# A change to a kernel

A Trainium2 kernel in raw Bass. Each change is traced through the code before it is run; then its result is given, and at the end why.

## The inputs

From the reference program:

~~~python
D_MODEL = 1024
BATCH = 1
SEQ = 256
DEPTH = 1
MEM_LEN = 256
HEAD_DIM = 64
MIX_WIDTH = D_MODEL
DA_WIDTH = MIX_WIDTH // 2
SB_WIDTH = MIX_WIDTH - DA_WIDTH
DA_HEADS = DA_WIDTH // (2 * HEAD_DIM)
DA_V = 2 * HEAD_DIM
SB_HEADS = SB_WIDTH // HEAD_DIM
DA_Q_COLS = DA_HEADS * 2 * HEAD_DIM
DA_K_COLS = DA_HEADS * 2 * HEAD_DIM
DA_V_COLS = DA_HEADS * DA_V
SB_COLS = SB_HEADS * HEAD_DIM
IN_COLS = DA_Q_COLS + DA_K_COLS + DA_V_COLS + 3 * SB_COLS
ROT_DIM = HEAD_DIM // 4
ROPE_THETA = 500000.0
X_HEADS = 4
X_HEAD_DIM = D_MODEL // X_HEADS
D_FF = 4 * D_MODEL
Q_BLOCK = 128
EPS = 1e-6
ROPE_THETA_2 = 10000.0
NORM_EPS = 1e-6
NEG = -1e30
NSA_HEADS = 12
NSA_KV_GROUPS = 3
NSA_HPG = NSA_HEADS // NSA_KV_GROUPS
CMP_BLOCK = 32
CMP_STRIDE = 16
CMP_HIDDEN = 256
SLC_BLOCK = 64
SLC_TOPK = 16
WIN_SIZE = 512
SLC_Q_BLOCK = 64
WIN_Q_BLOCK = 128
DIL_PAIRS = ((128, 1), (512, 4), (2048, 16))
DIL_GROUPS = len(DIL_PAIRS)
DIL_HPG = 4
DIL_HEADS = DIL_GROUPS * DIL_HPG
def setup_inputs(seed=0):
    out = dict(first_inputs(seed))
    for name, value in second_inputs(seed + 1).items():
        if name != "x":
            out[name + "_2"] = value
    return out
def setup_inputs(seed=0):
    import zlib
    import numpy as np
    out = dict(_drawn_inputs(seed))
    spreads = {}
    factors = {'lambda_k1': 3.127,
     'lambda_q2': 3.306,
     'g_subln': 4.834,
     'g_cross': 8.0,
     'g_mem': 8.0,
     'g_mlp': 3.211,
     'norm1_g_2': 7.557,
     'q_norm_a_2': 8.0,
     'k_norm_cmp_2': 8.0,
     'k_norm_slc_2': 8.0,
     'k_norm_win_2': 8.0,
     'cmp_k_pos_2': 5.913,
     'q_norm_b_2': 8.0,
     'k_norm_b_2': 8.0,
     'norm2_g_2': 8.825,
     'cmp_v_pos_2': 6.064}
    for name, (base, spread) in spreads.items():
        noise = np.random.default_rng([zlib.crc32(name.encode()), seed]).standard_normal(out[name].shape)
        drawn = base * np.exp(spread * noise) if base else spread * noise
        out[name] = __import__('jax').numpy.asarray(drawn.astype(out[name].dtype))
    for name, factor in factors.items():
        out[name] = (out[name] * factor).astype(out[name].dtype)
    return out
~~~

## The kernel

This version passes the check below. Parts that the changes do not touch are left out, as marked.

~~~python
import math
from contextlib import ExitStack
import numpy as np
import concourse.bass as bass
from concourse import mybir
D = 1024
S = 256
P = 128
NT = S // P
KT = D // P
HD = 64
EPS = 1e-6
# ... lines 13 to 20 left out
C_ID, C_TRI, C_ONE = 0, 128, 256
# ... lines 22 to 28 left out
def constants():
# ... lines 30 to 49 left out
    for g, (win, dil) in enumerate(DIL):
# ... lines 51 to 56 left out
def build(nc, a, out):
# ... lines 58 to 60 left out
    with ctx:
# ... lines 62 to 67 left out
        LO = [sb(f"w_lo{i}", [P, 4096], f32r) for i in range(2)]
        XH = [sb(f"x_hi{i}", [P, 2048], f32r) for i in range(2)]
        XL = [sb(f"x_lo{i}", [P, 2048], f32r) for i in range(2)]
        xn = sb("xn", [P, NT, D])
        h = sb("h", [P, NT, D])
        gbuf = [sb(f"gain{i}", [P, D]) for i in range(2)]
        cst = sb("cst", [P, C_SMALL])
        mbf = sb("mbf", [P, P + C_ALL - C_SMALL], bf16)
        AR = sb("arena", [P, 16712])
        ST = sb("small", [P, 1710])
        posi = sb("posi", [P, NT], i32)
        PS = ctx.enter_context(nc.psum_tensor("ps", [P, 4096], f32))
        st_at = [0]
        def small(n):
            st_at[0] += n
            assert st_at[0] <= 1710, st_at[0]
            return ST[:, st_at[0] - n:st_at[0]]
        def bank(b, n=1):
            return PS[:, 512 * b:512 * (b + n)]
        ident = cst[:, C_ID:C_ID + P]
        tri = cst[:, C_TRI:C_TRI + P]
        negones = cst[:, C_ONE:C_ONE + P]
        identb = mbf[:, 0:P]
        def maskb(col, n):
            return mbf[:, P + col - C_SMALL:P + col - C_SMALL + n]
        u_qa, u_ka, u_va, u_vs = (AR[:, 1024 * i:1024 * i + 1024].rearrange("p (t c) -> p t c", t=NT)
                                  for i in range(4))
        qaT, kaT, qsT, ksT = (AR[:, 4096 + 1024 * i:5120 + 1024 * i] for i in range(4))
        kmT = AR[:, 8192:10240]
        vm = AR[:, 10240:12288].rearrange("p (t c) -> p t c", t=NT)
        memx = vm
        pr1 = [AR[:, 12288 + 512 * i:12800 + 512 * i] for i in range(4)]
        sbz = [AR[:, 0:768], AR[:, 14336:15104]]
        sba = [AR[:, 768:1536], AR[:, 15104:15872]]
        comb1 = AR[:, 15872:16384]
        sq1 = AR[:, 12288:13312]
        qxT = AR[:, 0:2048]
        u2 = AR[:, 0:2 * GM].rearrange("p (t c) -> p t c", t=NT)
        qT = AR[:, 8520:10056]
        kT = AR[:, 10056:11592]
        qbT = AR[:, 11592:13128]
        kbT = AR[:, 13128:14664]
        kdup = [AR[:, 11592:12360], AR[:, 12360:13128]]
# ... lines 111 to 116 stand in the diff
        ta = AR[:, 14664:16200]
        act_q = AR[:, 14664:15688]
        comb2 = gbuf[1][:, 0:256]
        g45 = AR[:, 8520:9544]
        sq_junk = AR[:, 14664:15688]
        sqb = xn[:, :, :].rearrange("p t c -> p (t c)")[:, 0:1536]
        eps = small(1)
        marks = small(40)
        ss_n, y0_n, nr_n = small(14), small(14), small(14)
        t_nr1, t_nr2 = small(48), small(48)
        rstd_n = small(14)
        r45 = small(2)
        rB, diag = AR[:, 15688:15944], AR[:, 15944:16200]
        den, nmx = small(160), small(160)
        coef = small(4)
        lamv = AR[:, 14848:15104]
        lamp = AR[:, 15104:15232]
        lams = small(2)
        lame = small(2)
        nlam = small(1)
        gsub = small(128)
        ss_s, y0_s, rs_s = small(8), small(8), small(8)
        posf = small(2)
        ang = small(32)
        rn = small(32)
        scs = small(32)
        rp = AR[:, 14336:14848]
        gq = small(6 * 64)
        T1, T2 = gbuf[1][:, 256:384], gbuf[1][:, 384:512]
        ss_h, y0_h, rs_h = small(24), small(24), small(24)
        pe2 = small(32)
        vecs = small(128)
        w2sb = sb("w2sb", [P, 2, 2, 64])
        sgn = small(72)
        smax = small(24)
        cden = small(24)
        dl = [small(24) for _ in range(4)]
        d8 = [small(8) for _ in range(3)]
        cwork = gbuf[0][:, :]
# ... lines 156 to 163 stand in the diff
        x_loaded, mem_loaded, cst_loaded = sem("x_loaded"), sem("mem_loaded"), sem("cst_loaded")
        msk_loaded, misc_loaded = sem("msk_loaded"), sem("misc_loaded")
        gain_loaded = [sem(f"gain_loaded{i}") for i in range(7)]
        out_stored = sem("out_stored")
        hi_done = sem("hi_done")
        lo_done = sem("lo_done")
        lo_first = sem("lo_first")
        w1_loaded = sem("w1_loaded")
        raw_used = sem("raw_used")
        strip_done = sem("strip_done")
        evac_done = sem("evac_done")
        tb_done = sem("tb_done")
        tb_hi = sem("tb_hi")
        tb_evac = sem("tb_evac")
        xn_ready = sem("xn_ready")
        norm_sq = sem("norm_sq")
        norm_used = sem("norm_used")
        src_ready = sem("src_ready")
        masks_ready = sem("masks_ready")
        rope_arg = sem("rope_arg")
        rope_sin = sem("rope_sin")
        lam_arg, lam_exp = sem("lam_arg"), sem("lam_exp")
        qk_ready = sem("qk_ready")
        sc_done = sem("sc_done")
        mx_done = sem("mx_done")
        ex_done = sem("ex_done")
        tr_done = sem("tr_done")
        pt_done = sem("pt_done")
        pv_done = sem("pv_done")
        post_done = sem("post_done")
        sub_sq, sub_y0 = sem("sub_sq"), sem("sub_y0")
        z_done, z_ln = sem("z_done"), sem("z_ln")
        z_sp, z_cum, z_at, z_pv = sem("z_sp"), sem("z_cum"), sem("z_at"), sem("z_pv")
        up_evac = sem("up_evac")
        sq_ready = sem("sq_ready")
        a_hi, a_lo = sem("a_hi"), sem("a_lo")
        hn_sq, hn_ss, hn_y0, hn_done = sem("hn_sq"), sem("hn_ss"), sem("hn_y0"), sem("hn_done")
        at_ready, ge_arg, ge_exp, hid_ready = (sem("at_ready"), sem("ge_arg"), sem("ge_exp"),
                                               sem("hid_ready"))
        kc_ss, kc_y0, kc_ready = sem("kc_ss"), sem("kc_y0"), sem("kc_ready")
        sg_arg, sg_exp = sem("sg_arg"), sem("sg_exp")
        cs_arg, cs_exp, pc_ready = sem("cs_arg"), sem("cs_exp"), sem("pc_ready")
# ... lines 206 to 213 left out
        dve_step = sem("dve_step")
# ... lines 215 to 239 left out
        for c, mode in enumerate(("tok", "tok", "tok", "T", "T", "tok")):
            col_strip(a["w_in"], 512 * c, 512, mode, 0)
        for c in range(4):
            col_strip(a["w_xkv"], 512 * c, 512, "T" if c < 2 else "tok", 1)
        for c in range(2):
            row_strip([(a["w_out"], 512 * c), (a["w_out"], 512 * c + 256)], 0, 4 * c, c == 0, c == 1)
        for c in range(2):
            col_strip(a["w_xq"], 512 * c, 512, "T", 1)
# ... lines 248 to 251 left out
        IN2 = len(strips)
# ... lines 253 to 270 left out
        W1_PARTS = [(kT.rearrange("p (k n) -> p k n", n=256), "cmp_k_w1_2", 8, 6),
# ... lines 272 to 274 left out
                    (AR[:, 16200:16712].rearrange("p (k n) -> p k n", n=256), "cmp_v_w1_2", 12, 2),
                    (xn[:, 1, 512:1024].rearrange("p (k n) -> p k n", n=256), "cmp_v_w1_2", 14, 2)]
        half_of = {}
        for n, (_, _, s) in enumerate(halves):
# ... lines 279 to 282 left out
        for s, d in enumerate(strips):
            if d["mode"] in ("tok", "T"):
                d["pair"] = 2 * (turn % 2) if not 6 <= s <= 9 else 2 * (s == 7)
                turn += 1
                banks = [d["pair"], d["pair"] + 1]
# ... lines 288 to 292 left out
            if d["mode"] in ("tok", "T") or d["last"]:
# ... lines 294 to 297 left out
        BANKED = [s for s, d in enumerate(strips) if d.get("last")]
        GAIN_OF = {11: 2, 15: 3, IN2 + 16: 6}
        def yb_bank(b):
            return 4 + (TB_Y2 + 4 + b) % 4
# ... lines 302 to 307 left out
        for t, hs in [(0, (0, 1)), (0, (2, 3)), (1, (0,)), (1, (1,)), (1, (2,)), (1, (3,))]:
            w = P * (t + 1)
            segs = []
            for hh in hs:
                for c in range(2):
                    r = slice(64 * c, 64 * c + 64)
                    segs.append(dict(
                        row=64 * c, qk=[(qaT[r, 256 * hh + P * t:256 * hh + P * t + P], kaT[r, 256 * hh:256 * hh + w])],
                        mask=[(w - P, maskb(C_CAUS, P))],
                        v=[u_va[:, k, P * hh:P * hh + P] for k in range(t + 1)], vw=P))
            units.append(dict(kind="diff", t=t, hs=hs, w=w, segs=segs, pr=pr1))
        U_X = len(units)
        for t in range(NT):
            for pair in range(2):
                segs = []
                for hh in (2 * pair, 2 * pair + 1):
                    segs.append(dict(
                        row=0, qk=[(qxT[:, 256 * k + P * t:256 * k + P * t + P], kmT[:, 256 * k:256 * k + 256])
                            for k in (2 * hh, 2 * hh + 1)],
                        mask=[], v=[vm[:, k, 256 * hh:256 * hh + 256] for k in range(NT)], vw=256))
                units.append(dict(kind="cross", t=t, hs=(2 * pair, 2 * pair + 1), w=256, segs=segs, pr=pr1))
        U_A = len(units)
        for t in range(NT):
            w = P * (t + 1)
            n = 4 if t == 0 else 2
            for u in range(12 // n):
                hs = tuple(range(n * u, n * u + n))
                segs = []
                for hh in hs:
                    r = slice(64 * (hh % 2), 64 * (hh % 2) + 64)
                    g = hh // 4
                    segs.append(dict(
                        row=r.start, qk=[(qbT[r, 256 * (hh // 2) + P * t:256 * (hh // 2) + P * t + P],
                             kbT[r, 256 * (hh // 2):256 * (hh // 2) + w])],
                        mask=[(0, maskb(C_DIL + 384 * g + P * t, w))],
                        v=[u2[:, k, VB + 64 * hh:VB + 64 * hh + 64] for k in range(t + 1)], vw=64))
                units.append(dict(kind="dil", t=t, hs=hs, w=w, segs=segs, pr=pr2))
        U_N = len(units)
        for t in range(NT):
            w = P * (t + 1)
            for u in range(6 if t == 0 else 12):
                hs = (2 * u, 2 * u + 1) if t == 0 else (u,)
                segs = []
                for hh in hs:
                    r = slice(64 * (hh % 2), 64 * (hh % 2) + 64)
                    g = hh // 4
                    for b, vcol in ((0, VS), (1, VW)):
                        kc = 768 * b + 256 * g
                        segs.append(dict(
                            row=r.start, qk=[(qT[r, 256 * (hh // 2) + P * t:256 * (hh // 2) + P * t + P], kT[r, kc:kc + w])],
# ... lines 358 to 360 left out
        NU = len(units)
# ... lines 362 to 379 left out
        def _(sp):
# ... lines 381 to 384 left out
            for n, name in enumerate(("lambda_q1", "lambda_q2", "lambda_k1", "lambda_k2")):
                misc.append((lamv[:, 64 * n:64 * n + 64], a[name][0].partition_broadcast(P)))
            misc.append((gsub, a["g_subln"][0].partition_broadcast(P)))
            for n, name in enumerate(("q_norm_a_2", "k_norm_slc_2", "k_norm_win_2", "q_norm_b_2",
                                      "k_norm_b_2", "k_norm_cmp_2")):
                misc.append((gq[:, 64 * n:64 * n + 64], a[name][0].partition_broadcast(P)))
            for n, name in enumerate(("cmp_k_pos_2", "cmp_v_pos_2")):
                misc.append((vecs[16 * n:16 * n + 16, :], a[name][0].rearrange("(t q) d -> t (q d)", q=2)))
            for n, name in enumerate(("cmp_k_w2_2", "cmp_v_w2_2")):
# ... lines 394 to 396 left out
            for n, (src, size, s) in enumerate(halves):
                if n in W1_AT:
                    sp.wait_ge(norm_used, 4)
                    sp.wait_ge(tb_done, 32)
                    for dst, kv, k0, nk in W1_PARTS[2 * W1_AT.index(n):2 * W1_AT.index(n) + 2]:
                        src1 = a[kv][0].rearrange("(k p) n -> p k n", p=P)[:, k0:k0 + nk, :]
# ... lines 403 to 409 left out
                if n >= 3:
# ... lines 411 to 416 left out
                    elif n - 3 == RAW_W1:
                        sp.wait_ge(raw_used, 1)
# ... lines 419 to 425 left out
                if n == 4:
                    sp.dma_start(AR[:, 0:C_ALL - C_SMALL], a["cst"][:, C_SMALL:C_ALL]).then_inc(msk_loaded, 16)
# ... lines 428 to 430 left out
            for b in range(4):
                t, c = b // 2, slice(512 * (b % 2), 512 * (b % 2) + 512)
# ... lines 433 to 436 left out
        def _(pool):
            for s in range(NS):
# ... lines 439 to 451 left out
                for q, n in enumerate(half_of[s]):
# ... lines 453 to 455 left out
                    for i, (c0, c1) in enumerate(parts):
# ... lines 457 to 463 left out
        def _(act):
            chain = [0]
            def link(ins):
                chain[0] += 1
                ins.then_inc(act_step, 1)
                act.wait_ge(act_step, chain[0])
            def norm_stats(i, src):
                if i == 1:
                    act.wait_ge(norm_used, i)
                junk = AR[:, 4096:5120] if i == 0 else sq_junk
# ... lines 474 to 476 left out
                c = slice(2 * i, 2 * i + 2)
# ... lines 478 to 480 left out
            def hi(s, part=None):
# ... lines 482 to 485 left out
                for q, n in enumerate(half_of[s]):
# ... lines 487 to 492 left out
            tb = [0]
            fill = [0]
            def fill_hi():
                buf, done = FILLS[fill[0]]
                act.wait_ge(strip_done, done)
                for b in range(4):
                    t, kh = b // 2, b % 2
                    act.wait_ge(tb_done, tb[0] + 1)
                    dst = XH[buf][:, 1024 * kh:1024 * kh + 1024].rearrange("p (k u) -> p k u", u=S)
                    src = bank(4 + tb[0] % 4).rearrange("p (k u) -> p k u", u=P)
                    nc.scalar.activation(dst[:, :, P * t:P * t + P], src, ACT.Copy).then_inc(tb_hi, 1)
                    tb[0] += 1
                fill[0] += 1
            def exps(n):
# ... lines 507 to 512 left out
                for i in range(last + 1):
                    c = slice(u["w"] * i, u["w"] * i + u["w"])
# ... lines 515 to 528 left out
            act.wait_ge(tb_done, 4)
# ... lines 530 to 537 left out
            tb[0] += 4
# ... lines 539 to 545 left out
            for half in range(2):
                if half == 0:
                    hi(9, 0)
                js = (2 * half, 2 * half + 1)
# ... lines 550 to 558 left out
                if half == 0:
# ... lines 560 to 563 left out
                for j in (2 * half, 2 * half + 1):
# ... lines 565 to 568 left out
                hi(10 + half)
# ... lines 570 to 585 left out
            def mlp(base, a0, abuf, before):
                for i in range(2, 16):
                    hi(base + i)
                    for j in range(8):
                        if up_strip(0, j) == i - 2:
                            act.wait_ge(sq_ready, a0 + j + 1)
                            act.wait_ge(strip_done, down_strip(base, j - 2) + 1 if j >= 2 else before)
                            c = slice(1024 * (j % 2), 1024 * (j % 2) + 1024)
# ... lines 594 to 639 left out
            for n in range(U_A, NU):
# ... lines 641 to 651 left out
            tb[0] = TB_Y2
# ... lines 653 to 667 left out
        def _(dve):
# ... lines 669 to 672 left out
            def link(ins):
                chain[0] += 1
                ins.then_inc(dve_step, 1)
                dve.wait_ge(dve_step, chain[0])
# ... lines 677 to 692 left out
            tb = [0]
            fill = [0]
# ... lines 695 to 706 left out
            def fill_lo():
                buf, done = FILLS[fill[0]]
                dve.wait_ge(strip_done, done)
                for b in range(4):
                    t, kh = b // 2, b % 2
                    dve.wait_ge(tb_hi, 4 * fill[0] + b + 1)
                    c = slice(1024 * kh, 1024 * kh + 1024)
                    dst = XL[buf][:, c].rearrange("p (k u) -> p k u", u=S)[:, :, P * t:P * t + P]
                    sub = XH[buf][:, c].bitcast(f32).rearrange("p (k u) -> p k u", u=S)[:, :, P * t:P * t + P]
                    src = bank(4 + tb[0] % 4).rearrange("p (k u) -> p k u", u=P)
                    V.tensor_tensor(dst, src, sub, ALU.subtract).then_inc(tb_evac, 1)
                    tb[0] += 1
                fill[0] += 1
            def tb_take(fn, last=None):
                dve.wait_ge(tb_done, tb[0] + 1)
                fn(bank(4 + tb[0] % 4)).then_inc(tb_evac, 1)
                tb[0] += 1
                dve.wait_ge(tb_evac, tb[0])
            def evac(s, dst, scale=None, rows=None, rb=False):
                d = strips[s]
                dve.wait_ge(strip_done, s + 1)
                src = bank(d["pair"], 2)
# ... lines 729 to 746 left out
            def residual(s, gain):
                r = BANKED.index(s)
                for b in range(4):
                    t, c = b // 2, slice(512 * (b % 2), 512 * (b % 2) + 512)
# ... lines 751 to 765 left out
            def broadcast_rstd(i, dst):
                for t in range(NT):
                    x = V.tensor_scalar(diag[:, P * t:P * t + P], ident, rstd_n[:, 2 * i + t:2 * i + t + 1], None,
# ... lines 769 to 778 left out
            for b in range(4):
                t, c = b // 2, slice(512 * (b % 2), 512 * (b % 2) + 512)
# ... lines 781 to 788 left out
            V.tensor_copy(mbf[:, P:], AR[:, 0:C_ALL - C_SMALL]).then_inc(masks_ready, 1)
            V.tensor_copy(identb, ident).then_inc(masks_ready, 1)
# ... lines 791 to 835 left out
            for x, dst, scale in ((0, qaT, 0.125), (1, kaT, 1.0)):
                for b in range(2):
                    tb_take(lambda src: V.tensor_scalar(dst[:, 512 * b:512 * b + 512], src, scale, None, ALU.mult))
# ... lines 839 to 875 left out
            dve.wait_ge(tb_done, 8)
# ... lines 877 to 891 left out
            for half in range(2):
                for j in (2 * half, 2 * half + 1):
# ... lines 894 to 896 left out
                if half == 0:
                    sub_norm()
                evac(8 + half, vm[:, :, 512 * half:512 * half + 512])
# ... lines 900 to 925 left out
            def activate(j, done, a0, abuf, i=None):
# ... lines 927 to 937 left out
                c = slice(1024 * (j % 2), 1024 * (j % 2) + 1024)
# ... lines 939 to 986 left out
                link(V.tensor_tensor(va, va, vb, ALU.add))
                dve.wait_ge(hn_y0, i + 1)
                newton(rs_h[:, 0:2 * heads], ss_h[:, 0:2 * heads], y0_h[:, 0:2 * heads], HD)
                r = bc(rs_h[:, 0:2 * heads].rearrange("p (t m) -> p t m", t=NT).unsqueeze(3), [P, NT, heads, HD])
                for o in outs:
                    link(V.tensor_tensor(o, va, r, ALU.mult))
                signal(hn_done, 1)
            def u2_evac(c):
                evac(IN2 + c, u2[:, :, 512 * c:512 * c + strips[IN2 + c]["w"]], rows=r45)
            def dup_views(buf):
                v = buf.rearrange("p (t g d c) -> p t g d c", t=NT, g=3, d=2)
                return [v[:, :, :, 0, :], v[:, :, :, 1, :]]
            u2_evac(0)
            u2_evac(1)
            x = u2[:, :, QA:QA + 768].rearrange("p t (m c) -> p t m c", c=HD)
            head_norm(0, QA, 12, 0, [x])
            u2_evac(2)
            for kv, col in ((0, KC), (1, VC)):
                for o in dup_views(cdup[:, 768 * kv:768 * kv + 768]):
                    link(V.tensor_copy(o, u2[:, :, col:col + 192].rearrange("p t (g c) -> p t g c", g=3)))
            signal(at_ready, 1)
            u2_evac(3)
            gv = sgn.rearrange("p (t c) -> p t c", t=NT)
            V.tensor_scalar(gv, u2[:, :, GA:GA + 36], -80.0, None, ALU.max).then_inc(sg_arg, 1)
            tb_take(lambda src: V.tensor_copy(pe2, src[:, 0:32]))
            for b in range(3):
                dve.wait_ge(tb_done, tb[0] + 1)
                src = bank(4 + tb[0] % 4)
                link(V.tensor_copy(kc2[0:64, 512 * b:512 * b + 512], src[0:64, :]))
                V.tensor_copy(kc2[64:128, 512 * b:512 * b + 512].rearrange("p (g u) -> p g u", u=S)[:, :, 0:S - 1],
                              src[64:128, :].rearrange("p (g u) -> p g u", u=S)[:, :, 1:S]).then_inc(tb_evac, 1)
                tb[0] += 1
                dve.wait_ge(tb_evac, tb[0])
            for kv in range(2):
                at = AT[:, 720 * kv:720 * kv + 720].rearrange("p (y g c) -> p y g c", y=16, g=3)
                src = kc2[:, 768 * kv:768 * kv + 768].rearrange("p (g c y z) -> p y g c z", g=3, y=8, z=2)
                for th in range(2):
                    pe = pe2[:, 16 * kv + 8 * th:16 * kv + 8 * th + 8]
                    link(V.tensor_tensor(at[:, 8 * th:8 * th + 8], src[:, :, :, th:th + CMP_N, 0],
                                         bc(pe.unsqueeze(2).unsqueeze(2), [P, 8, 3, CMP_N]), ALU.add))
            signal(at_ready, 1)
            for b in range(3):
                tb_take(lambda src: V.tensor_scalar(qT[:, 512 * b:512 * b + 512], src, 0.125, None, ALU.mult))
# ... lines 1030 to 1036 stand in the diff
            V.tensor_scalar(hu, hg, -2.0 * math.sqrt(2.0 / math.pi), 80.0, ALU.mult, ALU.min).then_inc(ge_arg, 1)
            dve.wait_ge(ge_exp, 1)
            link(V.tensor_scalar(hu, hu, 1.0, None, ALU.add))
            link(V.reciprocal(hu, hu))
            V.tensor_tensor(hx, hx, hu, ALU.mult).then_inc(hid_ready, 1)
            u2_evac(5)
# ... lines 1043 to 1051 stand in the diff
            link(V.tensor_tensor(kt_, kcn, kcn, ALU.mult))
            V.tensor_reduce(ss_h[0:15, 0:3], kt_.rearrange("p (g c) -> p g c", g=3), AX.X, ALU.add).then_inc(kc_ss, 1)
            for b in range(3):
                tb_take(lambda src: V.tensor_copy(kT[:, 512 * b:512 * b + 512], src))
            dve.wait_ge(kc_y0, 1)
            newton(rs_h[0:15, 0:3], ss_h[0:15, 0:3], y0_h[0:15, 0:3], HD)
            k3 = kcn.rearrange("p (g c) -> p g c", g=3)
            link(V.tensor_tensor(k3, k3, bc(rs_h[0:15, 0:3].unsqueeze(2), [15, 3, HD]), ALU.mult))
            link(V.tensor_tensor(k3, k3, bc(gq[0:15, 320:384].unsqueeze(1), [15, 3, HD]), ALU.mult))
            kd = kcd.rearrange("p (g d c) -> p g d c", g=3, d=2)
            t3 = kt_.rearrange("p (g c) -> p g c", g=3)
            cc, sn = cst[0:15, C_KCC:C_KCC + 32], cst[0:15, C_KCS:C_KCS + 32]
            for z in range(2):
                mine, other = k3[:, :, 32 * z:32 * z + 32], k3[:, :, 32 - 32 * z:64 - 32 * z]
                link(V.tensor_tensor(t3[:, :, 0:32], mine, bc(cc.unsqueeze(1), [15, 3, 32]), ALU.mult))
                link(V.tensor_tensor(t3[:, :, 32:64], other, bc(sn.unsqueeze(1), [15, 3, 32]), ALU.mult))
                for d in range(2):
                    link(V.tensor_tensor(kd[:, :, d, 32 * z:32 * z + 32], t3[:, :, 0:32], t3[:, :, 32:64],
                                         ALU.add if z else ALU.subtract))
            signal(kc_ready, 1)
# ... lines 1072 to 1078 stand in the diff
            dve.wait_ge(sg_exp, 1)
            link(V.tensor_scalar(sgn, sgn, 1.0, None, ALU.add))
            link(V.reciprocal(sgn, sgn))
            s4 = scb[:, :].rearrange("p (t m c) -> p t m c", t=NT, m=12)
            s3 = scb[:, :].rearrange("p (s c) -> p s c", c=CMP_N)
            cma = cst[:, C_CMA:C_CMA + 30].rearrange("p (t c) -> p t c", t=NT)
            cmm = cst[:, C_CMM:C_CMM + 30].rearrange("p (t c) -> p t c", t=NT)
            tb_take(lambda src: V.tensor_tensor(
                s4, src[:, 0:384].rearrange("p (t m c) -> p t m c", t=NT, m=12)[:, :, :, 0:15],
                bc(cma.unsqueeze(2), [P, NT, 12, CMP_N]), ALU.add))
            link(V.tensor_reduce(smax, s3, AX.X, ALU.max))
            V.tensor_tensor(s3, s3, bc(smax.unsqueeze(2), [P, 24, CMP_N]), ALU.subtract).then_inc(cs_arg, 1)
            link(V.memset(pc, 0.0))
            dve.wait_ge(cs_exp, 1)
            link(V.tensor_reduce(cden, s3, AX.X, ALU.add))
            link(V.reciprocal(cden, cden))
            g4 = sgn.rearrange("p (t m b) -> p t m b", t=NT, b=3)
            c3 = cden.rearrange("p (t m) -> p t m", t=NT)
            link(V.tensor_tensor(c3, c3, g4[:, :, :, 0], ALU.mult))
            link(V.tensor_tensor(s4, s4, bc(cmm.unsqueeze(2), [P, NT, 12, CMP_N]), ALU.mult))
            V.tensor_tensor(pc.rearrange("p (s c) -> p s c", c=32)[:, :, 0:15], s3,
                            bc(cden.unsqueeze(2), [P, 24, CMP_N]), ALU.mult).then_inc(pc_ready, 1)
            u2_evac(8)
            tb_take(lambda src: V.tensor_copy(pcT[:, 0:512], src))
            tb_take(lambda src: V.tensor_copy(pcT[:, 512:768], src[:, 0:256]))
            signal(pc_ready, 1)
            for b in range(3):
                t, c = divmod(512 * b, 768)
                if c + 512 <= 768:
                    tb_take(lambda src: V.tensor_copy(xn[:, t, c:c + 512], src))
                else:
                    dve.wait_ge(tb_done, tb[0] + 1)
                    src = bank(4 + tb[0] % 4)
                    link(V.tensor_copy(xn[:, t, c:768], src[:, 0:768 - c]))
                    V.tensor_copy(xn[:, t + 1, 0:c + 512 - 768], src[:, 768 - c:512]).then_inc(tb_evac, 1)
                    tb[0] += 1
                    dve.wait_ge(tb_evac, tb[0])
            for b in range(3):
                tb_take(lambda src: V.tensor_scalar(qbT[:, 512 * b:512 * b + 512], src, 0.125, None, ALU.mult))
            for b in range(3):
                tb_take(lambda src: V.tensor_copy(kbT[:, 512 * b:512 * b + 512], src))
            def post_nsa(n, u):
                k = len(u["segs"])
# ... lines 1122 to 1140 left out
            def gate_evac(g):
                s = IN2 + 9 + g
                dve.wait_ge(strip_done, s + 1)
                src = bank(strips[s]["pair"], 2).rearrange("p (t c) -> p t c", t=NT)
# ... lines 1145 to 1165 left out
            def hook2(i):
# ... lines 1167 to 1175 left out
                if i == NU:
# ... lines 1177 to 1180 left out
            unit_loop(U_A, NU, lambda n, u: (post_nsa if u["kind"] == "nsa" else post_dil)(n, u), hook2)
# ... lines 1182 to 1184 left out
            for b in range(4):
                t, n = b // 2, b % 2
                bank_wait(3, b)
                c = slice(512 * n, 512 * n + 512)
# ... lines 1189 to 1201 left out
        def _(pe):
            T = nc.tensor
            tb = [0]
# ... lines 1205 to 1209 left out
            def switch_rows(last):
                row_n[0] += 1
                last.then_inc(row_step, 1)
                pe.wait_ge(row_step, row_n[0])
            def three(dst, xh, xl, wh, wl, start, stop, w_stationary):
                pairs = [(xh, wh), (xh, wl), (xl, wh)] if not w_stationary else [(xh, wh), (xl, wh), (xh, wl)]
                for i, (x, w) in enumerate(pairs):
                    l, r = (w, x) if w_stationary else (x, w)
                    last = T.matmul(dst, l, r, start=start and i == 0, stop=stop and i == 2)
# ... lines 1219 to 1224 left out
            def strip(s, first=0, last=None, fill_waits={}, i=None):
# ... lines 1226 to 1244 left out
                b0 = 4 + 2 * (d["j"] % 2) if m == "up" else d.get("pair", 0)
                for n_step, (o, k) in enumerate(steps[first:last]):
                    if n_step in fill_waits:
                        pe.wait_ge(tb_evac, fill_waits[n_step])
# ... lines 1249 to 1259 left out
                    elif m in ("T", "up"):
# ... lines 1261 to 1279 left out
            def tb_bank():
                n = tb[0]
                if n >= 4:
                    pe.wait_ge(tb_evac, n - 3)
                tb[0] += 1
                return bank(4 + n % 4)
            def fill(k, posts={}):
                for b in range(4):
                    if b in posts:
                        pe.wait_ge(post_done, posts[b])
                    t, kh = b // 2, b % 2
                    pe.wait_ge(xn_ready, 4 * fills[0] + b + 1)
                    dst = tb_bank()
                    for q in range(4):
                        c = P * (4 * kh + q)
                        last = T.transpose(dst[:, P * q:P * q + P], xn[:, t, c:c + P], ident)
                    last.then_inc(tb_done, 1)
                fills[0] += 1
            def broadcast_rstd(dst):
                bcasts[0] += 1
                pe.wait_ge(diag_ready, 2 * bcasts[0])
                T.matmul(dst[:, 0:S], negones, diag, start=True, stop=True).then_inc(rb_done, 1)
            def head_T(src, n_pairs):
                for b in range(n_pairs // 2):
                    dst = tb_bank()
                    for q in range(4):
                        pair, t = 2 * b + q // 2, q % 2
                        last = T.transpose(dst[:, P * q:P * q + P], src(pair, t), ident)
                    last.then_inc(tb_done, 1)
            def unit_loop(n0, n1, hook):
                for i in range(n0, n1 + 2):
                    if i < n1:
# ... lines 1312 to 1315 left out
                        for si, sg in sorted(enumerate(u["segs"]), key=lambda e: e[1]["row"]):
                            if rows is not None and sg["row"] != rows:
# ... lines 1318 to 1322 left out
                            rows = sg["row"]
                            dst = bank(4 + i % 2)[:, u["w"] * si:u["w"] * si + u["w"]]
                            nq = len(sg["qk"])
                            for x, (q, k) in enumerate(sg["qk"]):
                                last = T.matmul(dst, q, k, start=x == 0, stop=x == nq - 1 and not sg["mask"])
                            for c, m in sg["mask"]:
                                last = T.matmul(dst[:, c:c + m.shape[1]], identb, m, start=False, stop=True)
# ... lines 1330 to 1332 left out
                    if n0 <= i - 1 < n1:
# ... lines 1334 to 1336 left out
                        for q in range(4):
                            last = T.transpose(bank(6)[:, P * q:P * q + P],
                                               units[i - 1]["pr"][(i - 1) % 2][:, P * q:P * q + P], ident)
                        last.then_inc(tr_done, 1)
                    if i - 2 >= n0:
# ... lines 1342 to 1348 left out
                        for si, sg in enumerate(u["segs"]):
                            for k in range(nk):
                                c = u["w"] * si + P * k
                                last = T.matmul(bank(7)[:, sg["vw"] * si:sg["vw"] * si + sg["vw"]],
                                                pt[:, c:c + P], sg["v"][k], start=k == 0, stop=k == nk - 1)
                        last.then_inc(pv_done, 1)
            def row_strips(s):
                strip(s, fill_waits={0: tb[0] - 3, 8: tb[0] - 1})
                pe.wait_ge(tb_evac, tb[0])
                strip(s + 1)
            def mlp_products(s0, s1):
                strip(s0)
                broadcast_rstd(bank(0))
                strip(s0 + 1)
                pe.wait_ge(rb_taken, bcasts[0])
                strip(s0 + 2)
                with pe.Fori(0, MLP_TURNS) as i:
                    for s in range(s0 + 3, s0 + 7):
                        strip(s, i=i)
                ups[0] += 2 * (MLP_TURNS - 1)
                a_n[0] += 2 * (MLP_TURNS - 1)
                strip(s1 - 1)
            pe.wait_ge(cst_loaded, 16)
            fill(0)
            strip(0, fill_waits={0: tb[0] - 2, 8: tb[0]})
            strip(1)
            strip(2)
            strip(3)
            broadcast_rstd(bank(4))
            pe.wait_ge(rb_taken, 1)
            fill(1)
            pe.wait_ge(qk_ready, 2)
            for u in (u_qa, u_ka):
                head_T(lambda pair, t: u[:, t, P * pair:P * pair + P], 4)
            strip(4)
            strip(5)
            pe.wait_ge(masks_ready, 2)
            pe.wait_ge(tb_evac, tb[0])
            pe.wait_ge(evac_done, strips[2]["evac"])
            def hook1(i):
                strip(6 + i // 4, 8 * (i % 4), 8 * (i % 4) + 8)
            unit_loop(0, U_X, hook1)
            def z_scores(j):
# ... lines 1392 to 1394 left out
                for hh in range(2):
                    if hh:
                        switch_rows(last)
                    r = slice(64 * hh, 64 * hh + 64)
                    for kt in range(2):
                        w = S - P * kt
                        c = 512 * kt + w * hh
                        T.matmul(b[:, c:c + w], ksT[r, S * j + P * kt:S * j + P * kt + P],
                                 qsT[r, S * j + P * kt:S * j + S], start=hh == 0, stop=True, skip_group_check=True)
                        last = T.matmul(b[:, c:c + P], identb, maskb(C_STR, P), start=False, stop=True,
                                        skip_group_check=True)
                last.then_inc(z_done, 1)
            def z_sums(j):
                pe.wait_ge(z_sp, j + 1)
                b, sp = bank(4 + 2 * (j % 2), 2), sbz[j % 2]
                for hh in range(2):
                    T.matmul(b[:, S * hh:S * hh + S], tri, sp[:, S * hh:S * hh + S], start=False, stop=True,
                             skip_group_check=True)
                    T.matmul(b[:, S * hh + P:S * hh + S], negones, sp[:, 512 + P * hh:512 + P * hh + P],
                             start=False, stop=True, skip_group_check=True)
                    last = T.matmul(b[:, 512 + P * hh:512 + P * hh + P], tri, sp[:, 512 + P * hh:512 + P * hh + P],
                                    start=False, stop=True, skip_group_check=True)
                last.then_inc(z_cum, 1)
            def z_out(j):
                pe.wait_ge(z_at, j + 1)
                w = sba[j % 2]
                for hh in range(2):
                    c = 64 * (2 * j + hh)
                    T.matmul(bank(2)[:, c:c + 64], w[:, S * hh:S * hh + P], u_vs[:, 0, c:c + 64], start=True, stop=True)
                    T.matmul(bank(3)[:, c:c + 64], w[:, S * hh + P:S * hh + S], u_vs[:, 0, c:c + 64],
                             start=True, stop=False)
                    last = T.matmul(bank(3)[:, c:c + 64], w[:, 512 + P * hh:512 + P * hh + P],
# ... lines 1427 to 1429 left out
            for half in range(2):
                z_scores(2 * half)
                z_scores(2 * half + 1)
                strip(8 + half, 0, 12)
                z_sums(2 * half)
                z_sums(2 * half + 1)
                strip(8 + half, 12)
                pe.wait_ge(evac_done, strips[7]["evac"])
                z_out(2 * half)
                z_out(2 * half + 1)
            fill(2)
            row_strips(10)
            fill(3)
            pe.wait_ge(tb_evac, tb[0])
            strip(12)
            broadcast_rstd(bank(7))
            strip(13)
            pe.wait_ge(evac_done, strips[13]["evac"])
            unit_loop(U_X, U_A, lambda i: None)
            fill(4, {3: U_A})
            row_strips(14)
            fill(5)
            pe.wait_ge(tb_evac, tb[0])
            mlp_products(MLP1, IN2)
            pe.wait_ge(up_evac, 8)
            fill(6)
            strip(IN2, fill_waits={0: tb[0] - 2, 8: tb[0]})
            for c in range(1, 4):
                strip(IN2 + c)
            dst = tb_bank()
            pe.wait_ge(misc_loaded, 16 * 16)
            T.transpose(dst[:, 0:32], vecs[0:32, :], ident[0:32, 0:32]).then_inc(tb_done, 1)
            pe.wait_ge(at_ready, 1)
            cd = [cdup[:, 768 * i:768 * i + 768].rearrange("p (t g c) -> p t g c", t=NT, g=3) for i in range(2)]
            head_T(lambda pair, t: cd[pair // 3][:, t, pair % 3, :], 6)
            pe.wait_ge(hn_done, 1)
            head_T(lambda pair, t: u2[:, t, QA + P * pair:QA + P * pair + P], 6)
            strip(IN2 + 4)
            pe.wait_ge(at_ready, 2)
            dst = tb_bank()
            pe.wait_ge(w1_loaded, 16 * len(W1_PARTS))
            raw_wait(pe, RAW_W1)
# ... lines 1472 to 1488 stand in the diff
                for g in range(3):
                    for i in range(1 if kv == 0 else 4):
                        o = dst[32 * i:32 * i + 15, 256 * kv + 64 * g:256 * kv + 64 * g + 64]
                        for half in range(2):
                            c = 90 * kv + 45 * half + 15 * g
                            last = T.matmul(o, hx[:, c:c + 15], w2sb[:, kv, half, :], start=half == 0, stop=half == 1)
            last.then_inc(tb_done, 1)
            pe.wait_ge(hn_done, 3)
            kd = [b.rearrange("p (t g c) -> p t g c", t=NT, g=3) for b in kdup]
            head_T(lambda pair, t: kd[pair // 3][:, t, pair % 3, :], 6)
            strip(IN2 + 6)
            pe.wait_ge(kc_ready, 1)
            dst = tb_bank()
            for g in range(3):
                last = T.transpose(dst[:, 16 * g:16 * g + 15], kcd[:, P * g:P * g + P], ident[0:15, 0:15])
            last.then_inc(tb_done, 1)
# ... lines 1505 to 1519 stand in the diff
            for lo4, hi4 in ((0, 4), (4, 6)):
                dst = tb_bank()
                for q in range(lo4, hi4):
                    last = T.transpose(dst[:, P * (q - lo4):P * (q - lo4) + P], pc[:, P * q:P * q + P], ident)
                last.then_inc(tb_done, 1)
# ... lines 1525 to 1542 stand in the diff
            pe.wait_ge(hn_done, 5)
            head_T(lambda pair, t: u2[:, t, KB + P * pair:KB + P * pair + P], 6)
            pe.wait_ge(tb_evac, tb[0])
            def hook2(i):
                k = (i - U_A) % 14
                if i - U_A < 28:
# ... lines 1549 to 1555 stand in the diff
            fill(9)
            pe.wait_ge(tb_evac, tb[0])
            mlp_products(MLP2, NS)
def _pieces():
    rest, out = 2 * math.pi, []
    for bits in (8, 9, 9):
        e = math.floor(math.log2(rest))
        q = 2.0 ** (e - bits + 1)
        p = math.floor(rest / q) * q
        out.append(p)
        rest -= p
# ... lines 1567 to 1573 stand in the diff
        "cmp_k_pos_2", "cmp_k_w1_2", "cmp_k_w2_2", "cmp_v_pos_2", "cmp_v_w1_2", "cmp_v_w2_2",
        "q_norm_b_2", "k_norm_b_2", "w_o_a_2", "w_o_b_2", "w_out_2", "norm2_g_2", "w_up_2", "w_down_2"]
def kernel(**inputs):
    import numpy as _np
    import concourse.bacc as _bacc
    from concourse import mybir as _mybir
    from concourse.bass_utils import run_bass_kernel_spmd as _run
    nc = _bacc.Bacc("TRN2", target_bir_lowering=False, num_devices=1, dynamic_dma_scratch_size=1024)
    arrays, aps = {}, {}
    for name in _INS:
        v = _np.ascontiguousarray(inputs[name])
        arrays[f"in_{name}"] = v
        aps[name] = nc.dram_tensor(f"in_{name}", v.shape, _mybir.dt.from_np(v.dtype), kind="ExternalInput").ap()
    arrays["in_cst"] = constants()
    aps["cst"] = nc.dram_tensor("in_cst", arrays["in_cst"].shape, _mybir.dt.float32, kind="ExternalInput").ap()
    out = nc.dram_tensor("out", (1, S, D), _mybir.dt.float32, kind="ExternalOutput").ap()
    build(nc, aps, out)
    r = _run(nc, [arrays], core_ids=[0])
    return r.results[0]["out"]
~~~

## The check

Each version is built for the chip and then run in the instruction-level simulator with its race detector on. The run must end, and the outputs must be finite and agree with the reference within bounds. A version can fail by a data race, a semaphore race, a deadlock, NaN or inf, wrong values, a read of memory that it has not written, or a refusal by the build. The simulator fills memory that was never written with NaN and refuses most reads of bytes that still belong to an earlier tile.

## Change 1, to the kernel above

~~~diff
--- before.py
+++ after.py
@@ -111,6 +111,7 @@
         cdup = AR[:, 13128:14664]
         kc2 = AR[:, 11592:13128]
         AT = AR[:, 13128:14568]
+        vcB = AR[:, 13128:13896]
         pc = AR[:, 11592:12360]
         pcT = AR[:, 12360:13128]
         pr2 = [AR[:, 14664 + 512 * i:15176 + 512 * i] for i in range(4)]
@@ -156,8 +157,8 @@
         hx, hu, hg = cwork[:, 0:180], cwork[:, 180:360], cwork[:, 360:540]
         kcn = cwork[0:15, 0:192]
         kcd = cwork[0:15, 192:576]
-        vcr = cwork[:, 576:768]
-        kcT = cwork[:, 768:816]
+        kcB = cwork[:, 576:672]
+        hrow = cwork[:, 768:1024]
         ktmp = cwork[:, 816:1008]
         scb = gbuf[1][:, 512:872]
         raw_loaded = [sem(f"raw_loaded{i}") for i in range(3)]
@@ -1030,7 +1031,17 @@
             head_norm(1, KS, 3, 1, dup_views(kdup[0]))
             head_norm(2, KW, 3, 2, dup_views(kdup[1]))
             u2_evac(4)
-            tb_take(lambda src: V.tensor_copy(hx, src[:, 0:180]))
+            link(V.memset(hrow, 0.0))
+            dve.wait_ge(tb_done, tb[0] + 1)
+            src = bank(4 + tb[0] % 4)
+            link(V.tensor_copy(hrow[0:45, :], src[0:45, 0:256]))
+            V.tensor_copy(hrow[64:109, :], src[64:109, 0:256]).then_inc(tb_evac, 1)
+            tb[0] += 1
+            V.memset(vcB, 0.0)
+            V.memset(kcB, 0.0)
+            tb_take(lambda src: V.tensor_copy(
+                hx.rearrange("p (v h c) -> p h v c", v=2, h=2),
+                src[:, 0:256].rearrange("p (h v c) -> p h v c", h=2, v=2)[:, :, :, 0:45]))
             link(V.tensor_tensor(hg, hx, hx, ALU.mult))
             link(V.tensor_scalar(hg, hg, 0.044715, 1.0, ALU.mult, ALU.add))
             link(V.tensor_tensor(hg, hg, hx, ALU.mult))
@@ -1043,9 +1054,11 @@
             dve.wait_ge(tb_done, tb[0] + 1)
             src = bank(4 + tb[0] % 4)
             link(V.tensor_copy(kcn, src[0:15, 0:192]))
+            vg = vcB.rearrange("p (g i c) -> p g i c", g=3, i=4)
+            vsrc = src[:, 256:448].rearrange("p (g c) -> p g c", g=3)
             for i in range(3):
-                link(V.tensor_copy(vcr[32 * i:32 * i + 15, :], src[32 * i:32 * i + 15, 256:448]))
-            V.tensor_copy(vcr[96:111, :], src[96:111, 256:448]).then_inc(tb_evac, 1)
+                link(V.tensor_copy(vg[32 * i:32 * i + 15, :, i, :], vsrc[32 * i:32 * i + 15]))
+            V.tensor_copy(vg[96:111, :, 3, :], vsrc[96:111]).then_inc(tb_evac, 1)
             tb[0] += 1
             dve.wait_ge(tb_evac, tb[0])
             kt_ = ktmp[0:15, :]
@@ -1072,7 +1085,13 @@
             x = u2[:, :, QB:QB + 768].rearrange("p t (m c) -> p t m c", c=HD)
             head_norm(3, QB, 12, 3, [x])
             u2_evac(6)
-            tb_take(lambda src: V.tensor_copy(kcT[:, :], src[:, 0:48]))
+            dve.wait_ge(tb_done, tb[0] + 1)
+            src = bank(4 + tb[0] % 4)[:, 0:48].rearrange("p (g c) -> p g c", g=3)[:, :, 0:15]
+            kb = kcB.rearrange("p (g z c) -> p g z c", g=3, z=2)
+            link(V.tensor_copy(kb[0:64, :, 0, 0:15], src[0:64]))
+            V.tensor_copy(kb[64:128, :, 1, 0:15], src[64:128]).then_inc(tb_evac, 1)
+            tb[0] += 1
+            dve.wait_ge(tb_evac, tb[0])
             signal(kc_ready, 1)
             head_norm(4, KB, 12, 4, [u2[:, :, KB:KB + 768].rearrange("p t (m c) -> p t m c", c=HD)])
             u2_evac(7)
@@ -1472,17 +1491,20 @@
             w1 = [[RAW[RAW_W1 % 3][:, 256 * k:256 * k + 256] for k in range(8)], []]
             for place, name, _, nk in W1_PARTS:
                 w1[name == "cmp_v_w1_2"] += [place[:, k, :] for k in range(nk)]
-            for kv in range(2):
-                for half in range(2):
-                    o = dst[:, 90 * kv + 45 * half:90 * kv + 45 * half + 45]
-                    for k in range(16):
-                        w = w1[kv][k][:, P * half:P * half + P]
-                        last = T.matmul(o, w, AT[:, 720 * kv + 45 * k:720 * kv + 45 * k + 45],
-                                        start=k == 0, stop=k == 15)
-                if kv == 0:
-                    last.then_inc(raw_used, 1)
+            for k in range(16):
+                for kv in range(2):
+                    last = T.matmul(dst[64 * kv:64 * kv + 45, 0:256], AT[:, 720 * kv + 45 * k:720 * kv + 45 * k + 45],
+                                    w1[kv][k], start=k == 0, stop=k == 15)
+                    if k == 7 and kv == 0:
+                        last.then_inc(raw_used, 1)
             last.then_inc(tb_done, 1)
-            strip(IN2 + 5)
+            strip(IN2 + 5, 0, 8)
+            pe.wait_ge(tb_evac, tb[0])
+            dst = tb_bank()
+            for half in range(2):
+                last = T.transpose(dst[:, P * half:P * half + 109], hrow[0:109, P * half:P * half + P], ident[0:109, 0:109])
+            last.then_inc(tb_done, 1)
+            strip(IN2 + 5, 8)
             pe.wait_ge(hid_ready, 1)
             dst = tb_bank()
             for kv in range(2):
@@ -1505,15 +1527,11 @@
             strip(IN2 + 7)
             pe.wait_ge(kc_ready, 2)
             dst = tb_bank()
-            for odd in range(2):
-                if odd:
-                    switch_rows(last)
-                for hh, t in [(hh, t) for hh in range(odd, 12, 2) for t in range(NT)]:
-                    r = slice(64 * (hh % 2), 64 * (hh % 2) + 64)
-                    c = 16 * (12 * t + hh)
-                    q = qT[r, 256 * (hh // 2) + P * t:256 * (hh // 2) + P * t + P]
-                    last = T.matmul(dst[:, c:c + 15], q, kcT[r, 16 * (hh // 4):16 * (hh // 4) + 15],
-                                    start=True, stop=True)
+            for t in range(NT):
+                for pair in range(6):
+                    c = 16 * (12 * t + 2 * pair)
+                    last = T.matmul(dst[:, c:c + 32], qT[:, 256 * pair + P * t:256 * pair + P * t + P],
+                                    kcB[:, 32 * (pair // 2):32 * (pair // 2) + 32], start=True, stop=True)
             last.then_inc(tb_done, 1)
             strip(IN2 + 8)
             pe.wait_ge(pc_ready, 1)
@@ -1525,18 +1543,11 @@
             strip(IN2 + 9)
             pe.wait_ge(pc_ready, 2)
             dsts = [tb_bank() for _ in range(3)]
-            for row in range(4):
-                if row:
-                    switch_rows(last)
-                for b, dst in enumerate(dsts):
-                    for q in (row, row + 4):
-                        t, hh = divmod(8 * b + q, 12)
-                        r = slice(32 * row, 32 * row + 15)
-                        g = hh // 4
-                        last = T.matmul(dst[:, 64 * q:64 * q + 64], pcT[r, P * (3 * t + g):P * (3 * t + g) + P],
-                                        vcr[r, 64 * g:64 * g + 64], start=True, stop=True)
-                    if row == 3:
-                        last.then_inc(tb_done, 1)
+            for b, dst in enumerate(dsts):
+                for q in (2 * b, 2 * b + 1):
+                    last = T.matmul(dst[:, 256 * (q % 2):256 * (q % 2) + 256], pcT[:, P * q:P * q + P],
+                                    vcB[:, 256 * (q % 3):256 * (q % 3) + 256], start=True, stop=True)
+                last.then_inc(tb_done, 1)
             pe.wait_ge(hn_done, 4)
             head_T(lambda pair, t: u2[:, t, QB + P * pair:QB + P * pair + P], 6)
             strip(IN2 + 10)
@@ -1549,7 +1560,7 @@
                     strip(IN2 + 11 + (i - U_A) // 14, 16 * k // 14, 16 * (k + 1) // 14)
             unit_loop(U_A, NU, hook2)
             assert tb[0] == TB_Y2, tb[0]
-            fill(7, {2: NU})
+            fill(7, {(3 - TB_Y2) % 4: NU})
             row_strips(IN2 + 13)
             fill(8)
             row_strips(IN2 + 15)
@@ -1567,7 +1578,7 @@
     return out + [float(np.float32(rest))]
 TWO_PI = _pieces()
 PI_LOW = float(np.nextafter(np.float32(math.pi), np.float32(0)))
-TB_Y2 = 57
+TB_Y2 = 58
 _INS = ["x", "mem", "positions", "g_mix", "w_in", "lambda_q1", "lambda_k1", "lambda_q2", "lambda_k2",
         "g_subln", "w_out", "g_cross", "g_mem", "w_xq", "w_xkv", "w_xo", "g_mlp", "w_up", "w_down",
         "g_final", "norm1_g_2", "w_in_2", "q_norm_a_2", "k_norm_cmp_2", "k_norm_slc_2", "k_norm_win_2",
~~~

### Trace

1. Hunks in order.
- Names: `vcB = AR[:, 13128:13896]`.
- Names in gbuf[0]: `kcB` = cols 576:672, `hrow` = 768:1024; `vcr`, `kcT` go.
- DVE, hidden stage: `hrow` memset, two copies from PSUM, one extra `tb_evac`, unlinked memsets of `vcB` and `kcB`, `hx` from a 4-D view.
- DVE: V rows go to `vg` blocks; K goes to `kb` blocks.
- PE: hidden product turned round (45 rows at partitions 0 and 64, 256 columns); `strip(IN2 + 5)` split round two transposes.
- PE: scores with K=128 and 32 columns; value product with K=128 and 256 columns; both lose `switch_rows`.
- `fill(7, ...)` key computed; `TB_Y2` 57 to 58.

2. Bank count. Fills 0 to 6 give 28, the two first `head_T` calls 4, total 32. Then pe2 33, cd 36, q 39, hidden 40, the new transpose 41, hid output 42, kd 45, kcd 46, scores 47, pc 49, values 52, QB 55, KB 58. That meets `assert tb[0] == TB_Y2`. On DVE the matching takes are hidden (`tb[0] += 1`), then `tb_take` for `hx`: also one more.

3. `fill(7)`: bank is 4 + (58 + b) % 4, so b=0..3 take banks 6, 7, 4, 5. Bank 7 holds PV output and needs `post_done`; (3-58) % 4 = 1, which is b=1. For 57 the formula gives 2, the old constant. Bank 6 at b=0 is now written before the `post_done` wait: was it evacuated? The last unit's PV reads `pt`, which comes out of bank 6, and PE issues that PV before the fill; the wait before it is in left-out lines 1342 to 1348. Even in the old order b=1 wrote bank 6 before the `post_done` wait at b=2, so the printed change moves no new bank ahead of its guard. Banks 4 and 5 come after b=1, hence after `post_done` NU.

4. Hidden product. `dst[64 * kv:64 * kv + 45, 0:256]`, stationary AT block [128,45], moving `w1[kv][k]` [128,256]. First trip kv=0,k=0 start, then kv=1,k=0 start; both groups stay open in one bank. Does the second start clear the first's bits? The Trainium skill's PSUM page gives the zero region as the bank times the 32-partition quadrants written: 45 rows from 0 cover quadrants 0 and 1, 45 rows from 64 cover 2 and 3, and groups in different quadrants are independent. Trip k=7 adds normally, k=15 stops. Output start 64 is a legal column tile. Both have K=128, one row tile, so no row-tile collision. The group bookkeeping for two open groups is not shown.

5. `raw_used` at k=7, kv=0: `w1[0]` starts with RAW k=0..7, and later k come from `W1_PARTS`. All RAW reads are issued by then, and matmuls complete in program order. The increment happens once, as `sp.wait_ge(raw_used, 1)` expects.

6. `hrow`. DVE: `link(V.memset(hrow, 0.0))`, wait `tb_done`, linked copy of rows 0:45, then rows 64:109 with `tb_evac`. PE: `pe.wait_ge(tb_evac, tb[0])` where tb[0]=40 counts the hidden bank. Rows 45:64 hold zero from the memset, so the read of `hrow[0:109, ...]` finds everything written. Output [128,109] at columns 0:109 and 128:237.
The `hx` view reads h*128 + v*64 + 0..44, at most column 236: written. Destination is (v h c), 90*v + 45*h + c, the index that `c = 90 * kv + 45 * half + 15 * g` uses. Correct values.

7. Does `hrow` clash with `ktmp` (816:1008)? `ktmp` is written after the DVE `tb_take` for `hx`, which waits for the transposes. Closed. Earlier content of gbuf[0] is a gain row; `hx` itself overwrote that row at the same stage, and the reload gate for gain 6 is in left-out lines. The last new read there is `kcB` in the scores, earlier than the old last read of `vcr`.

8. Does the split introduce a cycle? PE runs eight steps of strip IN2+5, then waits for `tb_evac`. DVE reaches that copy after `u2_evac(4)` and `tb_done` 40, both issued earlier by PE. So PE and DVE do not wait in a ring. However `ge_arg` now depends on the first half of strip IN2+5, which needs the ACT-made high half. If ACT waited for `ge_arg` before `hi(IN2 + 5)` this would stop; ACT's lines 594 to 639 are left out. A strip of this "tok" type has 16 steps, as `strip(8 + half, 0, 12)` and `strip(8 + half, 12)` show, so 0..8 and 8.. cover it.

9. `vcB` memset over AT (13128:14568): AT's last readers are the hidden matmuls. DVE has waited `tb_done` for their last one, so the overwrite is ordered. kdup ends at 13128, pcT ends at 13128, ta starts at 14664: no overlap. kbT (13128:14664) is written in the KB takes, whose `tb_done` follows the value matmuls on PE. Closed.

10. The memsets of `vcB` and `kcB` carry no increment. Is the later write or PE read ordered? The next DVE instruction is the `hx` copy with `tb_evac`, waited by DVE itself, and several linked operations follow before `vg` is written. The Trainium skill calls the VectorE queue strict FIFO and names one intervening DVE operation plus a semaphore as removing the stale-read case. PE reads only after `kc_ready` 2 and `pc_ready` 2, signalled far later. Ordered, provided the detector credits a later completion on the same engine with earlier ones.

11. V blocks: `vg[32i:32i+15, :, i, :]` takes `vsrc` [15,3,64], columns 256 + 64g. The PE wrote those rows for i=0..3 when kv=1. All other elements are zero. `kb[0:64, :, 0, 0:15]` and `kb[64:128, :, 1, 0:15]` take the two duplicated halves of the transposed `kcd`; only written columns 16g..16g+14 are read.

12. Scores: t=0, pair=0 writes columns 0:32; t=1, pair=5 writes 16*22=352 to 384. Rows 0:64 of qT (even head) meet z=0, rows 64:128 meet z=1, group pair//2 equals hh//4. Column 15 of each slot is zero and the take reads 0:15. Same values as before, no row switch needed with K=128.

13. Values: q=3t+g; pc block q holds slots 4q..4q+3 at rows 32i. `vcB` block q%3 is group g, column 64i. For b=1: q=2 gives columns 0:256 (t=0, heads 8..11), q=3 gives 256:512 (t=1, heads 0..3). The old flat index 8b+q' matches. Pads of pc come from `V.memset(pc, 0.0)`, and pcT is copied over all 128 rows, so K=128 reads only written finite data. Two single-matmul groups share a bank with disjoint columns; nothing accumulates across them. `switch_rows` both counts and waits for itself, so removing calls leaves no orphan wait.

14. Weighing. No fault found. Among the points left open are ACT's order round `ge_exp` and the treatment of two open groups in one bank. The riskiest new access is the interleaved hidden accumulation, closed by the bank-by-quadrant zero region; next is the `vcB` overwrite of AT, closed by `dve.wait_ge(tb_done, tb[0] + 1)`. The forecast is a pass.

Verdict before the run: it passes the check (chance of passing: 79 in 100).

### Result

The version passed the check. It also gave the right result on a Trainium2 chip.

## Why change 1 passed

A near version failed with a data race:

~~~text
PsumBankConflict: PSUM bank conflict (core 0): DVE READ(ps) and the earlier PE WRITE(ps) both use PSUM bank 7, partitions 0-31, and nothing orders them: the earlier instruction is PE instruction #3691 and engine DVE is only synchronized with PE instructions through #3683.
Prior Instruction I-6688 :  PE Matmult out=[dt.float32@ps_set+3968:[[4096, 128], [1, 128]]] in=[dt.float32@cst_set:[[644, 128], [1, 128]], dt.float32@xn_set+896:[[2048, 128], [1, 128]]] start_tensor_calc=True stop_tensor_calc=True is_transpose=True tile_size=(128, 128) tile_position=(0, 0)  update:S[tb_done]++1
[cut]
~~~

From that version to this one:

~~~diff
--- before.py
+++ after.py
@@ -1561,5 +1561,5 @@
             unit_loop(U_A, NU, hook2)
             assert tb[0] == TB_Y2, tb[0]
-            fill(7, {2: NU})
+            fill(7, {(3 - TB_Y2) % 4: NU})
             row_strips(IN2 + 13)
             fill(8)
~~~

The near version broke in `fill(7, ...)`, where the order of the banks moved. The added hidden transpose uses one more `tb_bank()`, so `TB_Y2` moves from 57 to 58. Transposes go to `bank(4 + n % 4)`: from 57, b = 0..3 took banks 5, 6, 7, 4; from 58 they take 6, 7, 4, 5. Bank 7 also holds the unit loop's value products, written to `bank(7)`. `tb_evac` does not cover that use; `post_done` does. The wait must therefore stand at or before b = 1, and `{(3 - TB_Y2) % 4: NU}` gives 1 for 58 and the old 2 for 57.

The near version kept `{2: NU}`. Its message names a PE transpose into `ps_set+3968`, column 384 of bank 7 (3584 + 384), reading `xn_set+896`: t = 0, c = 896, so b = 1, q = 3. That write preceded the wait at b = 2, and nothing ordered it against a DVE read of bank 7, likely in the last unit's post-processing (its lines are left out). The rule that unordered DVE and PE uses of one bank and partitions conflict is in the message and on the Trainium skill's PSUM page. In the earlier kernel the old key matched 57.

The trace in hindsight. The forecast was right, and step 3 decided it: it found bank 7 at b = 1 and the guard there; step 2's count of 58 recounts correctly. Step 14 ranked other accesses as riskiest, though the near version shows the fill's guard was the thin one.

Step 10 is false in "one intervening DVE operation plus a semaphore": the Trainium skill's VectorE page says each alone removes the stale read.

Step 3 on bank 6 and step 8 on ACT's order rested on left-out lines. Step 8's 16 steps for `IN2 + 5` were a guess too: the quoted calls print no count, but 0 to 8 and 8 onward cover any count. The pass settles the check's acceptance of the two open groups and the absence of a deadlock; the chip run gave the right result.

To carry over. When a change adds or removes a take from a rotating set of PSUM banks, recompute which later take lands on a bank with a second user, and check that the wait for that user stands at or before that take.
